# A change to a kernel

A Trainium2 kernel in Tile. Each change is traced through the code before it is run; then its result is given, and at the end why.

## The inputs

From the reference program:

~~~python
D_MODEL = 1024
BATCH = 1
SEQ = 256
DEPTH = 1
SB_HEADS = 8
SB_HEAD_DIM = 64
SB_WIDTH = SB_HEADS * SB_HEAD_DIM
SB_BLOCK = 128
GLA_HEADS = 4
GLA_DK = 64
GLA_DV = 128
GLA_KW = GLA_HEADS * GLA_DK
GLA_VW = GLA_HEADS * GLA_DV
GLA_RANK = 16
GLA_TAU = 16.0
GLA_CHUNK = 64
D_FF = 2816
CONV_WIDTH = 3
EPS = 1e-6
IN_SIZES = (SB_WIDTH, SB_WIDTH, SB_WIDTH,
            GLA_KW, GLA_KW, GLA_VW, GLA_VW,
            GLA_RANK,
            D_MODEL, D_MODEL)
IN_TOTAL = sum(IN_SIZES)
D_POOL = D_MODEL // 2
POOL_WINDOWS = (2, 4, 8, 16)
N_POOL_GROUPS = len(POOL_WINDOWS)
POOL_GROUP_DIM = D_POOL // N_POOL_GROUPS
V_HEAD_DIM = 64
N_HEADS = (D_MODEL // 2) // V_HEAD_DIM
D_ATTN = N_HEADS * V_HEAD_DIM
D_MIX = D_POOL + D_ATTN
QK_NOPE_DIM = 64
QK_ROPE_DIM = 32
QK_DIM = QK_NOPE_DIM + QK_ROPE_DIM
Q_LORA_RANK = D_MODEL // 4
KV_LORA_RANK = D_MODEL // 8
ROPE_THETA = 10000.0
Q_BLOCK = 128
D_IN_PROJ = D_POOL + Q_LORA_RANK + KV_LORA_RANK + QK_ROPE_DIM
N_EXPERTS = 32
def setup_inputs(seed=0):
    out = dict(first_inputs(seed))
    for name, value in second_inputs(seed + 1).items():
        if name != "x":
            out[name + "_2"] = value
    return out
def setup_inputs(seed=0):
    import zlib
    import numpy as np
    out = dict(_drawn_inputs(seed))
    spreads = {}
    factors = {'b_gate': 2.955, 'conv_b': 3.005, 'b_gate_up_2': 8.0, 'b_down_2': 8.0, 'b_router_2': 3.091}
    for name, (base, spread) in spreads.items():
        noise = np.random.default_rng([zlib.crc32(name.encode()), seed]).standard_normal(out[name].shape)
        drawn = base * np.exp(spread * noise) if base else spread * noise
        out[name] = __import__('jax').numpy.asarray(drawn.astype(out[name].dtype))
    for name, factor in factors.items():
        out[name] = (out[name] * factor).astype(out[name].dtype)
    return out
~~~

## The kernel

This version passes the check below. Parts that the changes do not touch are left out, as marked.

~~~python
from contextlib import ExitStack
import numpy as np
import concourse.bass as bass
import concourse.tile as tile
from concourse import mybir
F32 = mybir.dt.float32
F32R = mybir.dt.float32r
BF16 = mybir.dt.bfloat16
I32 = mybir.dt.int32
U32 = mybir.dt.uint32
AF = mybir.ActivationFunctionType
OP = mybir.AluOpType
AX = mybir.AxisListType
PSUM = bass.MemoryType.PSUM
PE = mybir.EngineType.PE
P = 128
T = 256
D = 1024
DC = 8
NF = 22
NE = 32
CAP = 64
EPS = 1e-6
NEG = -1.0e30
RING_A = 3
RING_B = 2
RING_X = 2
RING_C = 4
RING = RING_A + RING_B + RING_X + RING_C
EARLY = 3
QSCALE = 96.0 ** -0.5
ALPHA = 1.702
LIMIT = 7.0
VEC = {}
# ... lines 35 to 40 left out
NVEC = _n
CST = {}
# ... lines 43 to 47 left out
NCST = _n
# ... lines 49 to 60 left out
TWO_PI = 6.283185307179586
MAGIC = 12582912.0
PI_LO = 3.1415925
TWO_PI_PARTS = (6.28125, 0.0019350051879882812, 3.0199159795074593e-07)
W_IN_ORDER = (("gqk", 1536), ("gv", 2048), ("sbq", 0), ("sbk", 512), ("sbv", 1024), ("gr", 2560),
# ... lines 66 to 69 left out
    def put(name, v):
        (a, b), m = (CST[name], c) if name in CST else (CS1[name], c1)
        m[:, a:b] = v
    put("suf", np.where(i[:, None] >= i[None, :], -1.0, 0.0))
    same = (i[:, None] // 64) == (i[None, :] // 64)
# ... lines 75 to 99 left out
def layout(inp):
# ... lines 101 to 136 left out
    o["wo2"] = kp(a["w_out_2"][0])
    o["gf2"] = np.concatenate([col(a["g_ffn_norm_2"]), col(a["g_final_2"])], 1)
    o["wr"] = kp(a["w_router_2"][0])
    o["br"] = a["b_router_2"]
    wgu = a["w_gate_up_2"][0].reshape(NE, 2, 4, P, 2, D)
    wdn = a["w_down_2"][0].reshape(NE, 1, 2, 4, P, D)
    o["wexp"] = np.concatenate([wgu.transpose(0, 4, 1, 3, 2, 5).reshape(NE, 4, P, 4096),
                                wdn.transpose(0, 1, 2, 4, 3, 5).reshape(NE, 2, P, 4096)], 1)
    o["wexp"][NE - 1, 4:6] = wdn[NE - 1, 0].reshape(2, 4, P, 2, 512).transpose(3, 2, 0, 1, 4).reshape(2, P, 4096)
    o["bgu"] = a["b_gate_up_2"][0].reshape(NE, 4, 512).transpose(1, 0, 2).reshape(P, 512)
    o["bdn"] = a["b_down_2"][0]
    return {k: np.ascontiguousarray(v) for k, v in o.items()}
def build(nc, tc, a, out, dump=lambda name, ap: None, upto=99):
    ctx = ExitStack()
    mm = nc.tensor.matmul
# ... lines 152 to 155 left out
    with ctx:
        enter = ctx.enter_context
        enter(tc.manual_schedule(engines={PE, mybir.EngineType.SP}))
        cp = enter(tc.tile_pool(name="cp", bufs=1))
        ring = [enter(tc.tile_pool(name="ra", bufs=RING_A))] * RING_A
        rx = enter(tc.tile_pool(name="rx", bufs=RING_X))
        aux = enter(tc.tile_pool(name="aux", bufs=4, space=PSUM))
        front = ExitStack()
        fenter = front.enter_context
        mmp = fenter(tc.tile_pool(name="mm", bufs=4, space=PSUM))
        hls = [fenter(tc.tile_pool(name="hl", side="right", bufs=2))] * 2
        fc = fenter(tc.tile_pool(name="fc", side="right", bufs=1))
        rs = fenter(tc.tile_pool(name="rs", side="right", bufs=1))
        phase = ExitStack()
        ctx.push(phase)
        def table(name, after=None):
            phase.close()
            with tc.issue_after(after.ins) if after else ExitStack():
                pre = tc.keep_in_program_order(nc.scalar.preload_act_table_set(name))
            phase.enter_context(tc.issue_after(pre.ins if hasattr(pre, "ins") else pre))
        LNEXP = "natural_log_exp_and_others"
        table(LNEXP)
        def load(pool, name, shape, ap, rows=P):
            t = pool.tile(shape, F32, name=name)
            nc.sync.dma_start(out=t if rows == P else t[0:rows, :], in_=ap)
            return t
        def ring_tile():
            ring.append(ring.pop(0))
            return ring[-1].tile([P, 4096], F32, name="w")
        def wload(ap, n=4096):
            t = ring_tile()
            nc.sync.dma_start(out=t[:, :n], in_=ap)
            return t
        def eload(i):
            t = ring_tile()
            cuts = (0, 4096) if i < 6 * NE - 4 else (0, 2048, 4096) if i < 6 * NE - 1 else (0, 2048, 3072, 4096)
            for p, q in zip(cuts, cuts[1:]):
                nc.sync.dma_start(out=t[:, p:q], in_=a["wexp"][i // 6, i % 6, :, p:q])
            return t
        def bank(pool, name):
            return pool.tile([P, 512], F32, name=name)
        xs = ExitStack()
        hl0 = hls[0]
        hls.append(xs.enter_context(tc.tile_pool(name="hx", side="right", bufs=1)))
        def hl_tiles(shape, name=""):
            hls.append(hls.pop(0))
            return [hls[-1].tile(shape, F32R, name=name + n) for n in ("hi", "lo")]
        xhl = rx.tile([P, 4096], F32, name="w")
        halves = [xhl[:, i * 2048:(i + 1) * 2048].rearrange("p (k t) -> p k t", k=DC).bitcast(F32R) for i in range(2)]
        xsq = rx.tile([P, 4096], F32, name="w")
        xT, sq = (xsq[:, i * 2048:(i + 1) * 2048].rearrange("p (k t) -> p k t", k=DC) for i in range(2))
        vecs = load(fc, "vecs", [P, NVEC], a["vecs"])
        for c in range(2):
            nc.sync.dma_start(out=xT[:, 4 * c:4 * c + 4, :], in_=a["xT"][:, 4 * c:4 * c + 4, :])
        w0 = ring_tile()
        for p, q in ((0, 128), (128, 256), (256, 512)):
            nc.sync.dma_start(out=w0[:].rearrange("p (k n) -> p k n", k=DC)[:, :, p:q], in_=a["win"][0, :, :, p:q])
        cst2 = load(cp, "cst2", [P, NCS2], a["cst2"])
        gf2 = load(cp, "gf2", [P, 2 * DC], a["gf2"])
        cst1 = load(fc, "cst1", [P, NCS1], a["cst1"])
        def vec(name, j=0, n=1):
            s = VEC[name][0]
            return vecs[:, s + j:s + j + n]
        def const(name):
            (s, e), t = (CST[name], cst) if name in CST else (CS1[name], cst1)
            return t[:, s:e]
        def const2(name):
            s, e = CS2[name]
            return cst2[:, s:e]
        ident = const2("ident")
        ones = cp.tile([P, P], F32, name="ones")
        nc.vector.memset(ones, 1.0)
        def rstd(ps, n, name, y=None):
            u = rs.tile([P, T], F32, name="rs_u")
            l = rs.tile([P, T], F32, name="rs_l")
            if y is None:
                y = rs.tile([P, T], F32, name=name)
# ... lines 233 to 240 left out
        def split(src, n, name=""):
            hi, lo = hl_tiles([P, n], name)
            act(hi, src, AF.Copy)
            vtt(lo, src, hi[:].bitcast(F32), op=OP.subtract)
            return hi, lo
        def split3(src, k, n):
            hi, lo = hl_tiles([P, 1024])
            hv = hi[:].rearrange("p (k n) -> p k n", k=k)
            lv = lo[:].rearrange("p (k n) -> p k n", k=k)
            act(hv, src, AF.Copy)
            vtt(lv, src, hv.bitcast(F32), op=OP.subtract)
            return hv, lv
        def unit_b(ps, hv, lv, xh, xl, nk, k0=0, k1=None, start=True):
            ks = range(k0, nk if k1 is None else k1)
            for k in ks:
                mm(ps, hv[:, k, :], xh[:, k, :], start=start and k == 0, stop=False, skip_group_check=True)
                mm(ps, hv[:, k, :], xl[:, k, :], start=False, stop=False, skip_group_check=True)
            for k in ks:
                mm(ps, lv[:, k, :], xh[:, k, :], start=False, stop=k == nk - 1, skip_group_check=True)
# ... lines 260 to 300 left out
        def run(gen):
            for _ in gen:
                pass
        def fill(gens, n):
            for _ in range(n):
                while gens:
                    try:
                        next(gens[0])
                        break
                    except StopIteration:
                        gens.pop(0)
        def colsum(sq, nk, ps, start=True, stop=True):
            for k in range(nk):
                mm(ps, ones, sq[:, k, :], start=start and k == 0, stop=stop and k == nk - 1, skip_group_check=True)
# ... lines 315 to 323 left out
        ap1 = ats.enter_context(tc.tile_pool(name="ap1", side="right", bufs=1))
        tp = ats.enter_context(tc.tile_pool(name="tp", side="right", bufs=2))
        cst = load(ap1, "cst", [P, NCST], a["cst"])
        nones = ap1.tile([P, P], F32, name="nones")
# ... lines 328 to 331 left out
        def s2():
            return ap1.tile([P, 512], F32, name="s2", bufs=3)
        wt = {}
        for j, (name, _) in enumerate(W_IN_ORDER):
            wt[name] = (lambda j=j: wload(a["win"][j].rearrange("p k n -> p (k n)")))
        gqk = ap1.tile([P, 4, T], F32, name="gqk")
        gq, gk = gqk[:, 0:2, :], gqk[:, 2:4, :]
        vv = ap1.tile([P, 4, 512], F32, name="vv")
        gv, sbv = vv[:, 0:2, :], vv[:, 2:4, :]
        qk = ap1.tile([P, 8, T], F32, name="qk")
        sbq, sbk = qk[:, 0:4, :], qk[:, 4:8, :]
        gr = ap1.tile([P, 4, T], F32, name="gr")
        gates = ap1.tile([P, 16, T], F32, name="gates")
        r0 = rs.tile([P, T], F32, name="r")
        rcol = fc.tile([P, 2], F32, name="rcol")
        r0b = r0[:].unsqueeze(1).to_broadcast([P, 2, T])
        def ev_cols(dst, scale=None):
            def f(j, ps):
                o, i = dst[:, 2 * j:2 * j + 2, :], ps[:].rearrange("p (a t) -> p a t", a=2)
                if scale is None:
                    vtt(o, i, r0b, op=OP.mult)
                else:
                    stt(o, i, scale, r0b, op0=OP.mult, op1=OP.mult)
            return f
        def ev_gqk(j, ps):
            ev_cols((gq, gk)[j], (0.125, None)[j])(0, ps)
        def ev_rows(dst):
            def f(tt, ps):
                act(dst[:, tt, :], ps, AF.Copy, scale=rcol[:, tt:tt + 1])
            return f
        def later(f):
            yield from f()
# ... lines 364 to 371 left out
        wgs = tuple(ap1.tile([P, DC, 16], F32R, name=n) for n in ("wgh", "wgl"))
# ... lines 373 to 376 left out
        gaT = ap1.tile([16, T], F32, name="gaT")
        vtt(gaT, gaps[:16, :T], r0[0:16, :], op=OP.mult)
        rps = bank(aux, "aux")
        for tt in range(2):
# ... lines 381 to 395 left out
        for tt in range(2):
# ... lines 397 to 400 left out
        ls = ap1.tile([P, 2, 256], F32, name="ls")
# ... lines 402 to 412 left out
        cums = ap1.tile([P, 2, 4, 64], F32, name="ls")
# ... lines 414 to 416 left out
        qdki = ap1.tile([P, 4, T], F32, name="qdki")
        qd, ki = qdki[:, 0:2, :], qdki[:, 2:4, :]
        ke = ap1.tile([P, 2, T], F32, name="ke")
        fl = lambda t: (t if isinstance(t, bass.AP) else t[:]).rearrange("p k t -> p (k t)")
        dec = ap1.tile([P, 2, 4], F32, name="dec")
# ... lines 422 to 433 left out
        gm = ap1.tile([P, 1, 128], I32, name="gm")
        nc.vector.tensor_copy(gm[:, 0, :], const("glamask"))
        attT = ap1.tile([P, 2, 4, 128], F32, name="attT")
        nc.gpsimd.memset(attT, 0.0)
        kps = bank(aux, "aux")
        for tt in range(2):
# ... lines 440 to 450 left out
        ket = ap1.tile([P, 2, 2, 128], F32, name="ls")
# ... lines 452 to 467 left out
        S = ap1.tile([P, 3, 2, 128], F32, name="S")
# ... lines 469 to 474 left out
        og = [bank(aux, "aux") for _ in range(2)]
# ... lines 476 to 487 left out
        og_s = ap1.tile([P, 2, 2, T], F32, name="gqk")
        gsq = ap1.tile([P, 2, 512], F32, name="attT")
# ... lines 490 to 497 left out
        gl = ap1.tile([P, 2, 512], F32, name="qdki")
# ... lines 499 to 504 left out
        bmask = ap1.tile([P, 128], BF16, name="bmask")
        nc.vector.tensor_copy(bmask, const("sbmask"))
        bid = fc.tile([P, 128], BF16, name="bid")
        nc.vector.tensor_copy(bid, ident)
        sh = ap1.tile([P, 4, T], F32R, name="sh")
        sl = ap1.tile([P, 4, T], F32R, name="sl")
        fill(fillers, 5)
        def sb_z(h):
# ... lines 513 to 520 left out
            l = tp.tile([P, 512], F32, name="t1")[:, :384]
            sp = tp.tile([P, 512], F32, name="t2")[:, :384]
# ... lines 523 to 527 left out
        def sb_c(z, sp):
            suf = const("suf")
            mm(z[:, 0:256], suf, sp[:, 0:256], start=False, stop=False, skip_group_check=True)
            mm(z[:, 128:256], nones, sp[:, 256:384], start=False, stop=False, skip_group_check=True)
            mm(z[:, 256:384], suf, sp[:, 256:384], start=False, stop=True, skip_group_check=True)
            w = tp.tile([P, 512], F32, name="t3")[:, :384]
            act(w, z[:, :384], AF.Exp)
            return w
        def sb_o(h, w, ops):
            o = ops[(h % 2) * 64:(h % 2) * 64 + 64, 0:256]
            mm(o, sbv[:, 0, h * 64:(h + 1) * 64], w[:, 0:256], start=True, stop=False, skip_group_check=True)
            mm(o[:, 128:256], sbv[:, 1, h * 64:(h + 1) * 64], w[:, 256:384], start=False, stop=True,
               skip_group_check=True)
        def sb():
            for p in range(4):
                zz = [sb_z(2 * p + i) for i in range(2)]
                yield
                ww = [sb_c(*v) for v in zz]
                yield
                o = bank(mmp, "mm")
                for i in range(2):
                    sb_o(2 * p + i, ww[i], o)
                act(sh[:, p, :], o[:, :T], AF.Copy)
                vtt(sl[:, p, :], o[:, :T], sh[:, p, :].bitcast(F32), op=OP.subtract)
                yield
# ... lines 553 to 557 left out
        for i, _ in enumerate(sb()):
# ... lines 559 to 563 left out
        posi = ap1.tile([P, T], I32, name="posi")
        nc.gpsimd.dma_start(out=posi, in_=a["pos"].to_broadcast([P, T]))
        rope = const("rope")
        cs = fc.tile([P, T], F32, name="cs")
# ... lines 568 to 582 left out
        bg2 = fc.tile([P, 16], F32, name="bg2")
# ... lines 584 to 598 left out
        yh = ap1.tile([P, DC, T], F32R, name="vv")
        yl = ap1.tile([P, DC, T], F32R, name="qk")
        wv = [w[:].rearrange("p (k n) -> p k n", k=4) for w in wb]
        for c2 in range(4):
# ... lines 603 to 610 left out
            ya = tp.tile([P, 512], F32, name="t1")
            yb = tp.tile([P, 512], F32, name="t2")
# ... lines 613 to 624 left out
        def ev_out(t0):
            def f(j, ps):
# ... lines 627 to 631 left out
                q = tp.tile([P, 2, T], F32, name="t3")
# ... lines 633 to 642 left out
        def ffn_split(w, i):
            v = w[:].rearrange("p (k n) -> p k n", k=DC)
            return zip(*[split3(v[:, :, (2 * i + s) * 128:(2 * i + s + 1) * 128], DC, 128) for s in range(2)])
# ... lines 646 to 652 left out
        ring.extend([enter(tc.tile_pool(name="rb", side="left", bufs=RING_B))] * RING_B)
        tp = xs.enter_context(tc.tile_pool(name="fp", side="right", bufs=2))
        table("gelu_apprx_tanh_and_others")
        acc = [bank(aux, "aux") for _ in range(4)]
        apad = [tp.tile([P, T + 2], F32, name="apad%d" % i, bufs=1) for i in range(2)]
# ... lines 658 to 660 left out
        def ffn_pair(j, hv, lv):
# ... lines 662 to 666 left out
            g = tp.tile([P, T], F32, name="ffg")
            vtt(g, ps[:, T:2 * T], rf, op=OP.mult)
            b = tp.tile([P, T], F32, name="ffb")
# ... lines 670 to 674 left out
            hi = tp.tile([P, T], F32R, name="ffh", bufs=4)
            lo = tp.tile([P, T], F32R, name="ffl", bufs=4)
# ... lines 677 to 679 left out
        def ffn_out(k, hv, lv, cs=range(8), first=False, last=False):
            hi, lo = actq[k]
            for c in cs:
                o = acc[c // 2][:, (c % 2) * T:(c % 2 + 1) * T]
                w1 = hv[:, c * 128:(c + 1) * 128]
                w2 = lv[:, c * 128:(c + 1) * 128]
                mm(o, w1, hi, start=first and c % 2 == 0, stop=False, skip_group_check=True)
                mm(o, w1, lo, start=False, stop=False, skip_group_check=True)
                mm(o, w2, hi, start=False, stop=last, skip_group_check=True)
# ... lines 689 to 713 left out
        bX = enter(tc.tile_pool(name="bX", side="left", bufs=1))
        bx = ExitStack()
        b2x = bx.enter_context(tc.tile_pool(name="b2x", side="left", bufs=1))
        X = bX.tile([P, DC, T], F32, name="X")
        vh = b2x.tile([P, DC, T], F32R, name="vh")
        vl = b2x.tile([P, DC, T], F32R, name="vl")
        gfa = fc.tile([P, DC], F32, name="gfa")
# ... lines 721 to 729 left out
        for c2 in range(4):
            q = tp.tile([P, 2, 2, T], F32, name="nsq", bufs=2)
# ... lines 732 to 735 left out
            for i in range(2):
                q_ = tp.tile([P, T], F32, name=("ffh", "ffl")[i], bufs=4)
                vtt(q_, q[:, i, 0, :], q[:, i, 1, :], op=OP.add)
                sums.append(q_)
        y12 = b2x.tile([P, 2, T], F32, name="y12")
        r1, r12 = y12[:, 0, :], y12[:, 1, :]
        r12b = r12.unsqueeze(1).to_broadcast([P, 2, T])
        def norms():
# ... lines 744 to 747 left out
            u12 = tp.tile([P, 2, T], F32, name="u12", bufs=1)
            l12 = tp.tile([P, 2, T], F32, name="l12", bufs=1)
# ... lines 750 to 762 left out
        def ev_qkv(j, ps):
            if j == 0:
                vtt(qkv["qkl"][:, 0:2, :], ps[:].rearrange("p (a t) -> p a t", a=2), r12b, op=OP.mult)
            else:
                vtt(qkv["qkl"][:, 2, :], ps[:, 0:T], r12, op=OP.mult)
                vtt(qkv["kr"], ps[0:64, T:2 * T], r12[0:64, :], op=OP.mult)
# ... lines 769 to 775 left out
        b2 = front.enter_context(tc.tile_pool(name="b2", side="right", bufs=1))
        b3x = ExitStack()
        b3 = b3x.enter_context(tc.tile_pool(name="b3", side="right", bufs=1))
# ... lines 779 to 784 left out
        wexp = [eload(i) for i in range(RING - RING_C - 2)]
        qkl = qkv["qkl"] = b3.tile([P, 3, T], F32, name="qkl")
        krd = b3.tile([P, T], F32, name="kr")
        kr = qkv["kr"] = krd[0:64, :]
        run(head)
        upad = b2.tile([P, 4, T + 16], F32, name="pa")
        nc.gpsimd.memset(upad[:, :, 0:16], 0.0)
        def ev_u(j, ps):
            vtt(upad[:, 2 * j:2 * j + 2, 16:], ps[:].rearrange("p (a t) -> p a t", a=2), r12b, op=OP.mult)
        ufill = [tile_b(w2s[1], DC, vh, vl, ev_u)]
        fill(ufill, 2)
        q2 = b3.tile([P, 3, T], F32, name="diff")
# ... lines 797 to 800 left out
        ra = rb = b3.tile([P, 2, T], F32, name="pt")
# ... lines 802 to 815 left out
        ps = bank(mmp, "mm")
# ... lines 817 to 819 left out
        q4 = b2x.tile([P, 8, T], F32, name="vh")
        k4 = b2x.tile([P, 8, T], F32, name="vl")
        for i in range(2):
            nc.vector.tensor_copy(k4[64:128, 4 * i:4 * i + 4, :], krd[64:128, :].unsqueeze(1).to_broadcast([64, 4, T]))
        V = b3.tile([P, 2, 512], F32, name="V")
# ... lines 825 to 842 left out
        for tt in range(2):
# ... lines 844 to 846 left out
        sA = b2.tile([P, 4, T + 16], F32, name="pb")
        sB = b3.tile([P, 4, T + 16], F32, name="pc")
        W = T + 16
# ... lines 850 to 854 left out
        tmp = b3.tile([P, 4, 16], F32, name="ptmp")
        diff = b3.tile([P, 4, T], F32, name="diff")
        yp = b3.tile([P, 4, T], F32, name="pc")
# ... lines 858 to 863 left out
        q3 = b2.tile([P, 4, T], F32, name="pb")
        mh = b2.tile([P, DC, T], F32R, name="wq")
        ml = [b2.tile([P, 4, T], F32R, name=n) for n in ("wkv", "pa")]
# ... lines 867 to 888 left out
        bmla = b3.tile([P, 128], BF16, name="bmla")
        nc.vector.tensor_copy(bmla, const("mlamask"))
        prt = {}
        def mla_s(h):
# ... lines 893 to 897 left out
            mx = b3.tile([P, 2], F32, name="mx", bufs=3)
# ... lines 899 to 901 left out
            if h % 2 == 0:
                prt[0] = b3.tile([P, 2, 384], F32, name=("qkl", "diff")[(h // 2) % 2])
            pr = prt[0][:, h % 2, :]
            sm = b3.tile([P, 2], F32, name="sm", bufs=3)
# ... lines 906 to 911 left out
        def mla_t(h, pr):
            ps = bank(mmp, "mm")
            for i in range(3):
                nc.tensor.transpose(ps[:, i * 128:(i + 1) * 128], pr[:, i * 128:(i + 1) * 128], ident)
            pt = b3.tile([P, 384], F32, name=("pt", "wpool")[h % 2])
            nc.scalar.copy(pt, ps[:, 0:384])
            return pt
        def mla_o(p, pts):
            ops = bank(mmp, "mm")
            for st_ in range(2):
                for i in range(2):
                    h = 2 * p + i
                    o = ops[i * 64:i * 64 + 64, 128 * st_:256]
                    mm(o, V[:, st_, h * 64:(h + 1) * 64], pts[i][:, 256 * st_:256 + 128 * st_], start=st_ == 0,
                       stop=st_ == 1, skip_group_check=True)
            act(q3[:, p, :], ops[:, 0:T], AF.Square)
            act(mh[:, 4 + p, :], ops[:, 0:T], AF.Copy, scale=vec("out_attn", p))
            stt(ml[1][:, p, :], ops[:, 0:T], vec("out_attn", p), mh[:, 4 + p, :].bitcast(F32),
                op0=OP.mult, op1=OP.subtract)
# ... lines 931 to 945 left out
        def out_part(half, ys, first):
            for k in range(4):
                kc = 4 * half + k
                hi, lo = split(wo2[half][:, k * 1024:(k + 1) * 1024], 1024)
                for tt in range(2):
                    s_ = slice(tt * 128, (tt + 1) * 128)
                    for nh in range(2):
                        n_ = slice(nh * 512, (nh + 1) * 512)
                        for part in range(3):
                            mm(ys[tt][nh], ml[half][:, k, s_] if part == 1 else mh[:, kc, s_], (hi, hi, lo)[part][:, n_],
                               start=first and k == 0 and part == 0, stop=k == 3 and part == 2, skip_group_check=True)
                    yield
        def residual():
            for tt in range(2):
                for c in range(DC):
                    mm(yb[tt][c // 4][:, (c % 4) * 128:(c % 4 + 1) * 128], X[:, c, tt * 128:(tt + 1) * 128], ident,
                       start=c % 4 == 0, stop=False, skip_group_check=True)
                yield
        pm_ = pool_mix()
        hd = heads()
        res = residual()
        outp = [out_part(0, yb, False)]
        next(pm_)
        for step, _ in enumerate(hd):
# ... lines 970 to 974 left out
            if prs_done[0] and len(wexp) < RING - RING_C - 1:
                bx.close()
                ring[:0] = [enter(tc.tile_pool(name="rc", side="left", bufs=1))]
# ... lines 978 to 981 left out
        ring[:0] = [enter(tc.tile_pool(name="re", side="left", bufs=1))]
# ... lines 983 to 985 left out
        x2m = bX.tile([P, 2, D], F32, name="X")
        x2 = x2m
        for tt in range(2):
# ... lines 989 to 992 left out
        for _ in range(3):
            next(op1)
        sta = bank(mmp, "mm")
        for tt in range(2):
# ... lines 997 to 1000 left out
        rt_ = b2.tile([P, 2], F32, name="rt_")
# ... lines 1002 to 1004 left out
        for tt in range(2):
# ... lines 1006 to 1010 left out
        ring[:0] = [enter(tc.tile_pool(name="rd", side="left", bufs=RING_C - 2))] * (RING_C - 2)
        mo = enter(tc.tile_pool(name="mo", side="right", bufs=1))
        rt = ExitStack()
        rp = rt.enter_context(tc.tile_pool(name="rp", side="right", bufs=1))
        pm = rt.enter_context(tc.tile_pool(name="pm", bufs=4, space=PSUM))
# ... lines 1016 to 1020 left out
        def token_rstd(name, src, junk):
            ss = mo.tile([P, 2, 2], F32, name="ss")
# ... lines 1023 to 1025 left out
            u = mo.tile([P, 2], F32, name="tr_u")
            l = mo.tile([P, 2], F32, name="tr_l")
            r = mo.tile([P, 2], F32, name=name)
# ... lines 1029 to 1037 left out
        hT = rp.tile([P, 2, DC, 128], F32, name="hT")
        for tt in range(2):
# ... lines 1040 to 1046 left out
        y = [[bank(aux, "aux") for _ in range(2)] for _ in range(2)]
        def y_init(tt, nh):
            mm(y[tt][nh], ident, x2m[:, tt, nh * 512:(nh + 1) * 512], start=True, stop=False, skip_group_check=True)
        lt = bank(pm, "pm")
        for tt in range(2):
# ... lines 1052 to 1055 left out
        lts = rp.tile([P, T], F32, name="lts")
# ... lines 1057 to 1059 left out
        for tt in range(2):
# ... lines 1061 to 1063 left out
        rm = token_rstd("rm", lambda tt, nh: x2m[:, tt, nh * 512:(nh + 1) * 512],
                        rp.tile([P, 512], F32, name="junk"))
        lg = rp.tile([P, 2, NE], F32, name="lg")
        for tt in range(2):
            stt(lg[:, tt, :], lps[:, tt * NE:(tt + 1) * NE], rm[:, tt:tt + 1], br, op0=OP.mult, op1=OP.add)
        dump("lg", lg)
        mx = rp.tile([P, 2, 8], F32, name="rmx")
        ix = rp.tile([P, 2, 8], U32, name="rix")
        ixf = rp.tile([P, 2, 4], F32, name="rixf")
        g4 = rp.tile([P, 2, 4], F32, name="g4")
        gs = rp.tile([P, 2], F32, name="gs")
        for tt in range(2):
# ... lines 1076 to 1078 left out
        oh = rp.tile([P, 8, NE], F32, name="roh")
        og = rp.tile([P, 8, NE], F32, name="rog")
        flat8 = lambda t: t[:].rearrange("p a b -> p (a b)").unsqueeze(2).to_broadcast([P, 8, NE])
        vtt(oh, const2("iota32").unsqueeze(1).to_broadcast([P, 8, NE]), flat8(ixf), op=OP.is_equal)
        M = rp.tile([P, 2, NE], F32, name="M")
        G = mo.tile([P, 2, NE], F32, name="G")
        nc.vector.tensor_reduce(M, oh[:].rearrange("p (t k) e -> p t e k", t=2), axis=AX.X, op=OP.add)
        ps = bank(pm, "pm")
# ... lines 1087 to 1091 left out
        for tt in range(2):
            mm(tot[:, 0:32], ones, M[:, tt, :], start=tt == 0, stop=tt == 1)
        pos = mo.tile([P, 2, NE], F32, name="pos1")
# ... lines 1095 to 1097 left out
        def onehots(es, scale, name, block=0, pool=None, ts=nc.gpsimd.tensor_scalar):
            t = (pool or wk).tile([P, 2, len(es) * CAP], F32, name=name)
            for i, e in enumerate(es):
                for tt in range(2):
                    ts(t[:, tt, i * CAP:(i + 1) * CAP], iota[:, block * CAP:(block + 1) * CAP], pos[:, tt, e:e + 1],
                       scale(e, tt), op0=OP.is_equal, op1=OP.mult)
            return t
        def rcol(e, tt):
            return rm[:, tt:tt + 1]
        def gcol(e, tt):
            return G[:, tt, e:e + 1]
        first_oh = onehots([0, 1], rcol, "oh", pool=mo, ts=vts)
        for tt in range(2):
# ... lines 1111 to 1114 left out
        vtt(og, oh, flat8(g4), op=OP.mult)
        nc.vector.tensor_reduce(G, og[:].rearrange("p (t k) e -> p t e k", t=2), axis=AX.X, op=OP.add)
        cf = rp.tile([1, 3, NE], F32, name="cf")
        over = rp.tile([1, 8], F32, name="over")
        word = mo.tile([1, 8], I32, name="word")
# ... lines 1120 to 1127 left out
        wk = enter(tc.tile_pool(name="wk", side="right", bufs=1))
        pgu = enter(tc.tile_pool(name="pgu", bufs=1, space=PSUM))
        pg = enter(tc.tile_pool(name="pg", bufs=2, space=PSUM))
        def gather(xg, oh, n, part):
            per = 512 // n
            ps = bank(pg, "tr")
            for j in range(per):
                for tt in range(2):
                    c = part * per + j
                    mm(ps[:, j * n:(j + 1) * n], x2m[:, tt, c * 128:(c + 1) * 128], oh[:, tt, :], start=tt == 0,
                       stop=tt == 1)
            cs_ = slice(part * per, (part + 1) * per)
            vtt(xg[:, cs_, :], ps[:].rearrange("p (a b) -> p a b", a=per),
                gf2[:, cs_].unsqueeze(2).to_broadcast([P, per, n]), op=OP.mult)
        def scatter(og, ot):
            ops = bank(pg, "tr")
            for tt in range(2):
                nc.tensor.transpose(ops[:, tt * 128:(tt + 1) * 128], og[:, tt, :], ident)
            nc.scalar.copy(ot, ops[:, 0:T])
        def hidden(e, xg, wg, wu, um):
            gu = [bank(pgu, "g"), bank(pgu, "u")]
            for i, ws in enumerate((wg, wu)):
                for hf in range(2):
                    q = 32 * (2 * i + hf)
                    mm(gu[i][hf * 64:hf * 64 + 64, :], ident[q:q + 32, q + e:q + e + 1].to_broadcast([32, CAP]),
                       bgu[q:q + 32, :], start=True, stop=False, skip_group_check=True)
                for k in range(DC):
                    for hf in range(2):
                        mm(gu[i][hf * 64:hf * 64 + 64, :], xg[:, k, :],
                           ws[k // 4][:, (k % 4) * D + hf * 512:(k % 4) * D + (hf + 1) * 512],
                           start=False, stop=k == DC - 1, skip_group_check=True)
                t = wk.tile([P, 512], F32, name="sg")
                if i == 0:
                    vts(um, gu[0], LIMIT, None, op0=OP.min)
                    act(t, um, AF.Sigmoid, scale=ALPHA)
                    vtt(um, um, t, op=OP.mult)
                else:
                    vts(t, gu[1], LIMIT, -LIMIT, op0=OP.min, op1=OP.max)
                    stt(um, t, 1.0, um, op0=OP.add, op1=OP.mult)
        def turn(um, at=None):
            ps = bank(pg, "tr")
            for j in range(4):
                nc.tensor.transpose(ps[:, j * 128:(j + 1) * 128], um[:, j * 128:(j + 1) * 128], ident)
            if at is None:
                at = wk.tile([P, 4, 2, CAP], F32, name="sg")
            nc.scalar.copy(at[:], ps[:].rearrange("p (a b c) -> p a b c", a=4, b=2))
            return at
        def down(at, wd):
            ps = bank(pg, "tr")
            for k in range(DC):
                for dh in range(2):
                    mm(ps[dh * 64:dh * 64 + 64, :], at[:, k % 4, k // 4, :],
                       wd[k // 4][:, (k % 4) * D + dh * 512:(k % 4) * D + (dh + 1) * 512],
                       start=k == 0, stop=k == DC - 1, skip_group_check=True)
            return ps
        def down_half(at, wdh):
            ps = bank(pg, "tr")
            for k in range(DC):
                r_ = slice((k % 2) * 64, (k % 2) * 64 + 64)
                mm(ps[r_, :], at[:, k % 4, k // 4, :], wdh[:, k * 512:(k + 1) * 512], start=k < 2, stop=k >= DC - 2,
                   skip_group_check=True)
            return ps
        def over_if(e, block):
            w = words[2 * (block - 1) + e // 16]
            return tc.If(((w >> (e % 16)) & 1) > 0, preferred_fallthrough_block=False)
        def over_hidden(e, wg, wu, room, block):
            xg_ = room[:, 0:512].rearrange("p (k n) -> p k n", k=DC)
            gather(xg_, onehots([e], rcol, "og", block), CAP, 0)
            hidden(e, xg_, wg, wu, room[:, 512:1024])
        def over_down(e, wd, room, block):
            ot_, um_ = room[:, 0:T], room[:, 512:1024]
            scatter(onehots([e, e], gcol, "og", block), ot_)
            at_ = turn(um_)
            for dh, ps in enumerate(down_half(at_, w) for w in wd) if e == NE - 1 else ((None, down(at_, wd)),):
                nc.scalar.copy(um_, ps)
                for tt in range(2):
                    for d_ in range(2) if dh is None else (dh,):
                        r_ = slice(d_ * 64, d_ * 64 + 64) if dh is None else slice(0, 128)
                        mm(y[tt][d_], ot_[r_, tt * 128:(tt + 1) * 128], um_[r_, :], start=False, stop=False,
                           skip_group_check=True)
        def over_now(e, wg, wu, wd, name):
            with over_if(e, 1):
                room = wk.tile([P, 1024], F32, name=name)
                over_hidden(e, wg, wu, room, 1)
                over_down(e, wd, room, 1)
        def over_rest(e, wx, room, block):
            with over_if(e, block):
                for i in range(4):
                    nc.sync.dma_start(out=wx[i], in_=a["wexp"][e, i])
                over_hidden(e, wx[0:2], wx[2:4], room, block)
                for i in range(2):
                    nc.sync.dma_start(out=wx[i], in_=a["wexp"][e, 4 + i])
                over_down(e, wx[0:2], room, block)
                if block < 3:
                    over_rest(e, wx, room, block + 1)
        def combine(ot, ds, tt, rows=slice(0, 128), halves=(0, 1)):
            for dh in halves:
                mm(y[tt][dh], ot[rows, tt * 128:(tt + 1) * 128], ds[rows, dh * 512:(dh + 1) * 512], start=False,
                   stop=False, skip_group_check=True)
        def xg_tile():
            return wk.tile([P, DC, 2 * CAP], F32, name="xg")
        def ot_tile():
            return wk.tile([P, T], F32, name="ot", bufs=2)
        bdn = load(wk, "ds", [P, D], a["bdn"], rows=NE)
        gt = ot_tile()
        oh = first_oh
        xg = xg_tile()
        for part in range(2):
            gather(xg, oh, 2 * CAP, part)
        ot = ot_tile()
        pend = None
        for e in range(NE):
            while len(wexp) < 6 * e + 6:
                wexp.append(eload(len(wexp)))
            wg, wu, wd = (wexp[6 * e + 2 * i:6 * e + 2 * i + 2] for i in range(3))
            odd = e % 2
            um = wk.tile([P, 512], F32, name="um")
            if e == NE - 1:
                for nh in range(2):
                    ps = bank(pg, "tr")
                    for j in range(4):
                        mm(ps[:, j * 128:(j + 1) * 128], ones, diag[:, 4 * nh + j, :], start=True, stop=True)
                    nc.scalar.copy(gfin[:, nh * 512:(nh + 1) * 512], ps)
            if odd and e + 1 < NE:
                oh = onehots([e + 1, e + 2], rcol, "oh", pool=mo)
            hidden(e, xg[:, :, odd * CAP:(odd + 1) * CAP], wg, wu, um)
            if e == 0:
                ps = bank(pg, "tr")
                for tt in range(2):
                    nc.tensor.transpose(ps[0:NE, tt * 128:(tt + 1) * 128], G[:, tt, :], ident)
                nc.scalar.copy(gt[0:NE, :], ps[0:NE, 0:T])
                scatter(onehots([0, 1], gcol, "og"), ot)
                for tt in range(2):
                    for nh in range(2):
                        mm(y[tt][nh], gt[0:NE, tt * 128:(tt + 1) * 128], bdn[0:NE, nh * 512:(nh + 1) * 512], start=False, stop=False,
                           skip_group_check=True)
                first_words = nc.values_load_multi_w_load_instructions(word[:, 0:2], min_val=0, max_val=65535)[1]
            words = first_words
            if odd and e >= EARLY:
                over_now(e, wg, wu, wd, "xg")
            if odd:
                while len(wexp) < min(6 * e + 4 + RING, 6 * NE):
                    wexp.append(eload(len(wexp)))
            if e == 0:
                at = turn(um)
            elif not odd:
                combine(*pend, 0)
                if e < EARLY:
                    at = turn(um)
                combine(*pend, 1)
                if e >= EARLY:
                    over_now(e, wg, wu, wd, "ds")
                    at = turn(um)
            elif e + 1 < NE:
                xg = xg_tile()
                gather(xg, oh, 2 * CAP, 0)
                at = turn(um)
                gather(xg, oh, 2 * CAP, 1)
                ot_next = ot_tile()
                scatter(onehots([e + 1, e + 2], gcol, "og"), ot_next)
            else:
                combine(ot, ds, 0, slice(0, 64))
                at = turn(um, wk.tile([P, 4, 2, 2 * CAP], F32, name="xg")[:, :, :, 0:CAP])
                combine(ot, ds, 1, slice(0, 64))
                ot_last = ot_tile()
                scatter(onehots([e, e], gcol, "og"), ot_last)
            while len(wexp) < min(6 * e + 4 + RING, 6 * NE):
                wexp.append(eload(len(wexp)))
            if not odd:
                ds = wk.tile([P, D], F32, name="ds")
            if e < NE - 1:
                ps = down(at, wd)
                for dh in range(2):
                    nc.scalar.copy(ds[odd * 64:odd * 64 + 64, dh * 512:(dh + 1) * 512], ps[dh * 64:dh * 64 + 64, :])
            if e == NE - 2:
                spare = ring_tile()
                res = [[spare[:, (2 * tt + nh) * 512:(2 * tt + nh + 1) * 512] for nh in range(2)] for tt in range(2)]
                gfin = spare[:, 2048:3072]
                diag = spare[:, 3072:4096].rearrange("p (c n) -> p c n", c=DC)
                for c in range(DC):
                    nc.gpsimd.tensor_scalar(diag[:, c, :], ident, gf2[:, DC + c:DC + c + 1], None, op0=OP.mult)
                _, rest = nc.values_load_multi_w_load_instructions(word[:, 6:7], min_val=0, max_val=262143)
                with tc.If(rest[0] > 0, preferred_fallthrough_block=False):
                    _, words = nc.values_load_multi_w_load_instructions(word[:, 0:6], min_val=0, max_val=65535)
                    wx = [ring_tile() for _ in range(4)]
                    for x in range(NE):
                        over_rest(x, wx, spare[:, 0:1024], 1 if x < EARLY else 2)
            while len(wexp) < min(6 * e + 6 + RING, 6 * NE):
                wexp.append(eload(len(wexp)))
            if odd and e + 1 < NE:
                pend = (ot, ds)
                ot = ot_next
        ds = wk.tile([P, D], F32, name="ds")
        ss = mo.tile([P, 2, 2], F32, name="ss")
        junk = wk.tile([P, 512], F32, name="sg")
        table(LNEXP, nc.scalar.copy(ds[:, 0:512], down_half(at, wd[0])))
        ps = down_half(at, wd[1])
        nc.scalar.copy(ds[:, 512:768], ps[:, 0:256])
        nc.vector.tensor_copy(ds[:, 768:1024], ps[:, 256:512])
        for tt in range(2):
            combine(ot_last, ds, tt, halves=(0,))
            act(junk, y[tt][0], AF.Square, accum_out=ss[:, tt, 0:1])
            vtt(res[tt][0], y[tt][0], gfin[:, 0:512], op=OP.mult)
        for tt in range(2):
            combine(ot_last, ds, tt, halves=(1,))
        u, b, r, l = (mo.tile([P, 2], F32, name=n) for n in ("fin_u", "fin_b", "fin_r", "fin_l"))
        vts(b, ss[:, :, 0], 1.0 / D, EPS, op0=OP.mult, op1=OP.add)
        for tt in range(2):
            c = slice(tt, tt + 1)
            act(junk, y[tt][1], AF.Square, accum_out=ss[:, tt, 1:2])
            act(l[:, c], ss[:, tt, 1:2], AF.Ln, scale=1.0 / D, bias=b[:, c])
# ... lines 1339 to 1344 left out
        for tt in range(2):
            act(res[tt][0], res[tt][0], AF.Copy, scale=rf[tt])
            stt(res[tt][1], y[tt][1], rf[tt], gfin[:, 512:1024], op0=OP.mult, op1=OP.mult)
            for nh in range(2):
                nc.sync.dma_start(out=out[0, tt * 128:(tt + 1) * 128, nh * 512:(nh + 1) * 512], in_=res[tt][nh])
def kernel(**inputs):
    import concourse.bacc as _bacc
    from concourse.bass_utils import run_bass_kernel_spmd as _run
    nc = _bacc.Bacc("TRN2", target_bir_lowering=False, num_devices=1)
    arrays = layout(inputs)
    a = {k: nc.dram_tensor("in_" + k, v.shape, mybir.dt.from_np(v.dtype), kind="ExternalInput").ap()
         for k, v in arrays.items()}
    out = nc.dram_tensor("out_0", (1, T, D), F32, kind="ExternalOutput").ap()
    with tile.TileContext(nc) as tc:
        build(nc, tc, a, out)
    r = _run(nc, [{"in_" + k: v for k, v in arrays.items()}], core_ids=[0])
    return r.results[0]["out_0"]
~~~

## The check

Each version is built for the chip and then run in the instruction-level simulator with its race detector on. The run must end, and the outputs must be finite and agree with the reference within bounds. A version can fail by a data race, a semaphore race, a deadlock, NaN or inf, wrong values, a read of memory that it has not written, or a refusal by the build. The simulator fills memory that was never written with NaN and refuses most reads of bytes that still belong to an earlier tile. Tile gives a tile its slot at its first write; tiles of one tag take their slots in the order in which the code first writes them, while other ready work may be reordered; a deadlock over slots is found when the kernel is built. The race detector takes semaphore waits and drains, with what follows from them, as order. Queue order serves between TensorE's matmuls and transposes, except in the row-tile case below; on another engine it does not order a compute instruction's write after an earlier compute instruction's read, whatever the distance. It also counts as data races, when nothing orders them, two engines on one PSUM bank and 32-partition quadrant, reads included; two matmuls from different row tiles of one tiling mode into one bank and quadrant; and two Pool instructions in which different Q7 cores both read or both write the same 16 partitions, the cores being counted from each operand's start partition. A wait on an engine's compute instruction covers its earlier compute instructions. Most reads of SBUF or PSUM bytes last written under another tensor's name are refused, padding included.

## Change 1, to the kernel above

~~~diff
--- before.py
+++ after.py
@@ -186,9 +186,9 @@
             t = ring_tile()
             nc.sync.dma_start(out=t[:, :n], in_=ap)
             return t
-        def eload(i):
-            t = ring_tile()
-            cuts = (0, 4096) if i < 6 * NE - 4 else (0, 2048, 4096) if i < 6 * NE - 1 else (0, 2048, 3072, 4096)
+        def eload(i, t=None, cuts=(0, 4096)):
+            if t is None:
+                t = ring_tile()
             for p, q in zip(cuts, cuts[1:]):
                 nc.sync.dma_start(out=t[:, p:q], in_=a["wexp"][i // 6, i % 6, :, p:q])
             return t
@@ -1236,19 +1236,13 @@
             gather(xg, oh, 2 * CAP, part)
         ot = ot_tile()
         pend = None
-        for e in range(NE):
+        for e in range(NE - 2):
             while len(wexp) < 6 * e + 6:
                 wexp.append(eload(len(wexp)))
             wg, wu, wd = (wexp[6 * e + 2 * i:6 * e + 2 * i + 2] for i in range(3))
             odd = e % 2
             um = wk.tile([P, 512], F32, name="um")
-            if e == NE - 1:
-                for nh in range(2):
-                    ps = bank(pg, "tr")
-                    for j in range(4):
-                        mm(ps[:, j * 128:(j + 1) * 128], ones, diag[:, 4 * nh + j, :], start=True, stop=True)
-                    nc.scalar.copy(gfin[:, nh * 512:(nh + 1) * 512], ps)
-            if odd and e + 1 < NE:
+            if odd:
                 oh = onehots([e + 1, e + 2], rcol, "oh", pool=mo)
             hidden(e, xg[:, :, odd * CAP:(odd + 1) * CAP], wg, wu, um)
             if e == 0:
@@ -1266,7 +1260,7 @@
             if odd and e >= EARLY:
                 over_now(e, wg, wu, wd, "xg")
             if odd:
-                while len(wexp) < min(6 * e + 4 + RING, 6 * NE):
+                while len(wexp) < min(6 * e + 4 + RING, 6 * NE - 6):
                     wexp.append(eload(len(wexp)))
             if e == 0:
                 at = turn(um)
@@ -1278,58 +1272,79 @@
                 if e >= EARLY:
                     over_now(e, wg, wu, wd, "ds")
                     at = turn(um)
-            elif e + 1 < NE:
+            else:
                 xg = xg_tile()
                 gather(xg, oh, 2 * CAP, 0)
                 at = turn(um)
                 gather(xg, oh, 2 * CAP, 1)
                 ot_next = ot_tile()
                 scatter(onehots([e + 1, e + 2], gcol, "og"), ot_next)
-            else:
-                combine(ot, ds, 0, slice(0, 64))
-                at = turn(um, wk.tile([P, 4, 2, 2 * CAP], F32, name="xg")[:, :, :, 0:CAP])
-                combine(ot, ds, 1, slice(0, 64))
-                ot_last = ot_tile()
-                scatter(onehots([e, e], gcol, "og"), ot_last)
-            while len(wexp) < min(6 * e + 4 + RING, 6 * NE):
+            while len(wexp) < min(6 * e + 4 + RING, 6 * NE - 6):
                 wexp.append(eload(len(wexp)))
             if not odd:
                 ds = wk.tile([P, D], F32, name="ds")
-            if e < NE - 1:
-                ps = down(at, wd)
-                for dh in range(2):
-                    nc.scalar.copy(ds[odd * 64:odd * 64 + 64, dh * 512:(dh + 1) * 512], ps[dh * 64:dh * 64 + 64, :])
-            if e == NE - 2:
-                spare = ring_tile()
-                res = [[spare[:, (2 * tt + nh) * 512:(2 * tt + nh + 1) * 512] for nh in range(2)] for tt in range(2)]
-                gfin = spare[:, 2048:3072]
-                diag = spare[:, 3072:4096].rearrange("p (c n) -> p c n", c=DC)
-                for c in range(DC):
-                    nc.gpsimd.tensor_scalar(diag[:, c, :], ident, gf2[:, DC + c:DC + c + 1], None, op0=OP.mult)
-                _, rest = nc.values_load_multi_w_load_instructions(word[:, 6:7], min_val=0, max_val=262143)
-                with tc.If(rest[0] > 0, preferred_fallthrough_block=False):
-                    _, words = nc.values_load_multi_w_load_instructions(word[:, 0:6], min_val=0, max_val=65535)
-                    wx = [ring_tile() for _ in range(4)]
-                    for x in range(NE):
-                        over_rest(x, wx, spare[:, 0:1024], 1 if x < EARLY else 2)
-            while len(wexp) < min(6 * e + 6 + RING, 6 * NE):
+            ps = down(at, wd)
+            for dh in range(2):
+                nc.scalar.copy(ds[odd * 64:odd * 64 + 64, dh * 512:(dh + 1) * 512], ps[dh * 64:dh * 64 + 64, :])
+            while len(wexp) < min(6 * e + 6 + RING, 6 * NE - 6):
                 wexp.append(eload(len(wexp)))
-            if odd and e + 1 < NE:
+            if odd:
                 pend = (ot, ds)
                 ot = ot_next
+        spare = ring_tile()
+        res = [[spare[:, (2 * tt + nh) * 512:(2 * tt + nh + 1) * 512] for nh in range(2)] for tt in range(2)]
+        gfin = spare[:, 2048:3072]
+        diag = spare[:, 3072:4096].rearrange("p (c n) -> p c n", c=DC)
+        for c in range(DC):
+            nc.gpsimd.tensor_scalar(diag[:, c, :], ident, gf2[:, DC + c:DC + c + 1], None, op0=OP.mult)
+        wx = [ring_tile() for _ in range(4)]
+        _, rest = nc.values_load_multi_w_load_instructions(word[:, 6:7], min_val=0, max_val=262143)
+        with tc.If(rest[0] > 0, preferred_fallthrough_block=False):
+            words = nc.values_load_multi_w_load_instructions(word[:, 0:6], min_val=0, max_val=65535)[1]
+            for x in range(NE):
+                over_rest(x, wx, spare[:, 0:1024], 1 if x < EARLY else 2)
+        words = first_words
+        p, q = NE - 2, NE - 1
+        wgu = [wexp[6 * p:6 * p + 4]] + [[eload(6 * q + i) for i in range(2)]]
+        wgu[1] += [eload(6 * q + 2 + i, wx[i]) for i in range(2)]
+        wdp = [eload(6 * p + 4 + i, wx[2 + i]) for i in range(2)]
+        um = wk.tile([P, 512], F32, name="um")
+        hidden(p, xg[:, :, 0:CAP], wgu[0][0:2], wgu[0][2:4], um)
+        combine(*pend, 0)
+        combine(*pend, 1)
+        over_now(p, wgu[0][0:2], wgu[0][2:4], wdp, "ds")
+        atp = turn(um, spare[:, 0:512].rearrange("p (a b c) -> p a b c", a=4, b=2))
+        wdq = [eload(6 * q + 4, None, (0, 2048, 4096)), eload(6 * q + 5, None, (0, 2048, 3072, 4096))]
+        um = wk.tile([P, 512], F32, name="um")
+        hidden(q, xg[:, :, CAP:2 * CAP], wgu[1][0:2], wgu[1][2:4], um)
+        over_now(q, wgu[1][0:2], wgu[1][2:4], wdq, "xg")
+        atq = turn(um, wk.tile([P, 4, 2, 2 * CAP], F32, name="xg")[:, :, :, 0:CAP])
+        for nh in range(2):
+            ps = bank(pg, "tr")
+            for j in range(4):
+                mm(ps[:, j * 128:(j + 1) * 128], ones, diag[:, 4 * nh + j, :], start=True, stop=True)
+            nc.scalar.copy(gfin[:, nh * 512:(nh + 1) * 512], ps)
+        otq = ot_tile()
+        scatter(onehots([q, q], gcol, "og"), otq)
+        ds = wk.tile([P, D], F32, name="ds")
+        ps = down(atp, wdp)
+        for dh in range(2):
+            nc.scalar.copy(ds[0:64, dh * 512:(dh + 1) * 512], ps[dh * 64:dh * 64 + 64, :])
+        for tt in range(2):
+            combine(ot, ds, tt, slice(0, 64))
         ds = wk.tile([P, D], F32, name="ds")
         ss = mo.tile([P, 2, 2], F32, name="ss")
         junk = wk.tile([P, 512], F32, name="sg")
-        table(LNEXP, nc.scalar.copy(ds[:, 0:512], down_half(at, wd[0])))
-        ps = down_half(at, wd[1])
+        table(LNEXP, nc.scalar.copy(ds[:, 0:512], down_half(atq, wdq[0])))
+        ps = down_half(atq, wdq[1])
         nc.scalar.copy(ds[:, 512:768], ps[:, 0:256])
         nc.vector.tensor_copy(ds[:, 768:1024], ps[:, 256:512])
         for tt in range(2):
-            combine(ot_last, ds, tt, halves=(0,))
+            combine(otq, ds, tt, halves=(0,))
             act(junk, y[tt][0], AF.Square, accum_out=ss[:, tt, 0:1])
             vtt(res[tt][0], y[tt][0], gfin[:, 0:512], op=OP.mult)
         for tt in range(2):
-            combine(ot_last, ds, tt, halves=(1,))
+            combine(otq, ds, tt, halves=(1,))
         u, b, r, l = (mo.tile([P, 2], F32, name=n) for n in ("fin_u", "fin_b", "fin_r", "fin_l"))
         vts(b, ss[:, :, 0], 1.0 / D, EPS, op0=OP.mult, op1=OP.add)
         for tt in range(2):
~~~

### Trace

1. The diff, hunk by hunk.
- `eload(i, t=None, cuts=(0, 4096))`: may now load into a given tile; ring tag "w" is otherwise used as before.
- `for e in range(NE - 2)`: loop trips 0..29; the `gfin` matmuls leave the loop.
- The three `while` limits change from `6 * NE` to `6 * NE - 6`, so `wexp` stops at 186 entries, indices 0..185.
- The last-expert branch and the e == NE-2 block leave the loop.
- After the loop: `spare`, `diag`, four `wx` tiles from the ring, and the `If` over `over_rest`.
- New tail for p = 30 and q = 31: loads into ring tiles and `wx`, two `hidden`, two `over_now`, `atp` in `spare[:, 0:512]`, `atq` in tag "xg", `otq`, two `ds`.
- The last lines use `atq`, `wdq`, `otq`.

2. Expert operands. For p, `xg[:, :, 0:CAP]` and `ot` rows 0:64 come from e = 29, where `onehots([e + 1, e + 2], ...)` names 30 and 31, so both halves belong to the right experts. For q, `otq` is built from `[q, q]`, which gives 128 rows, and `down_half` puts even k in rows 0:64 and odd k in 64:128. `combine(otq, ds, tt, halves=...)` therefore adds both partial sums. The arithmetic is consistent.

3. `spare` sharing. `room` is `spare[:, 0:1024]`, `gfin` is 2048:3072, `diag` is 3072:4096. `atp` takes 0:512 after the `If`, and `res` writes 0:2048 only after `down(atp, wdp)` in the data flow. `at[:]` on the view is the form the old last branch already used on a slice, shaped [P, 4, 2, 64]. No overlap of live data is found here; every use goes through the one tile `spare`, so Tile records the dependencies.

4. Small tags. `over_now(p, ..., "ds")` comes after both `combine(*pend, ...)`, the last readers of the e = 29 `ds`. `over_now(q, ..., "xg")` comes after `hidden(q, xg...)`, the last reader of `xg`. "ot" has two slots: the pending `ot`, the 30/31 `ot`, then `otq`; the first is finished at the `combine(*pend, 1)` line before `otq` is written. "um" is rewritten for q after `turn(um, ...)` for p. These tags drain in order.

5. Ring state after the loop. RING = 3 + 2 + 2 + 4 = 11. At e = 0 the limits give 15 and then 17. At e = 15 they give 6*15+4+11 = 105 and then 107. At e = 29 they give min(189, 186) = 186 and then min(191, 186) = 186. So tiles 180..185 of expert 30 are all loaded, 184 and 185 included.
- `spare` is the next ring tile and takes the place of 175.
- `wx[0..3]` take the places of 176, 177, 178, 179, that is `wu` and `wd` of expert 29.
All of those are finished after `hidden(29)`, `over_now(29)` and `down(29)`. The eleven slots now hold 180..185, `spare`, and four `wx`.

6. `wx` first written inside the `If`. `over_rest` writes `wx[i]` by DMA; later `eload(6 * q + 2 + i, wx[i])` writes the same tiles outside. Is any byte read before it is written? Outside the `If`, both halves of the use write whole [P, 4096] ranges (cuts 0, 4096) before `hidden(q)` or the down product reads them. The reads are covered either way.

7. The tail loads, in SP order, since `manual_schedule(engines={PE, ... SP})` keeps SP in the written order:
- (a) `eload(186)` into a new ring tile;
- (b) `eload(187)` into a new ring tile;
- (c) `eload(188)`, `eload(189)` into `wx[0]`, `wx[1]`;
- (d) `wdp = [eload(6 * p + 4 + i, wx[2 + i]) for i in range(2)]`, which loads 184 and 185 again into `wx[2]`, `wx[3]`;
- (e) `wdq`: two more ring tiles.
Counting ring steps from `wexp[0]`: 186 is `spare`, 187..190 are `wx`, (a) is step 191 and (b) is step 192. Eleven back are steps 180 and 181, which are `wgu[0][0]` and `wgu[0][1]`, the `wg` pair of expert p.

8. When are tiles 180 and 181 released? `hidden(p, xg[:, :, 0:CAP], wgu[0][0:2], ...)` reads them, and so does `over_now(p, wgu[0][0:2], wgu[0][2:4], wdp, "ds")` through `over_hidden`. A release depends on all accessors, so it falls after that `If` block. That same block calls `over_down(e, wd, room, 1)` with `wd = wdp`, whose `down(at_, wd)` reads `wx[2]` and `wx[3]` as written by (d). So the block depends on (d), (d) stands behind (a) and (b) on SP, and (b) needs a slot that is freed only behind the block. An `If` is scheduled as one unit, so its `over_hidden` cannot finish early to release the pair.

9. Can (a) or (b) find another slot? A ring place is a pool, not a fixed slot. The old copies `wexp[184]` and `wexp[185]` are written and then read by nobody in the new code, so their slots become free early. They help only if they belong to the same pools as steps 191 and 192.
The printed pool setup: `ra` 3, `rb` 2, `rx` 2, then `rc` bufs=1, `re` bufs=1, and `rd` 2, each put at the front of `ring`. Five expert tiles are loaded before `rc` is entered, under `len(wexp) < RING - RING_C - 1`, which is 6, so `rc` naturally serves index 5 and `re` index 6. The loads between those insertions are left out; this mapping fits the counts.
With it, 180 mod 11 = 4 and 181 mod 11 = 5: tile 181 is in `rc`, 182 in `re`. Step 191 might find the slot of 185 if the pools agree. Step 192 asks `rc`, whose only slot holds 181. That slot is not 184's or 185's, so (b) stays blocked.

10. Does the data make the overflow block skippable? The slot question is settled by the accessors when the kernel is scheduled, not by the value of `word`. Both the release and the dependence on `wdp` are recorded whether or not the branch is taken. PE is also kept in order, so `over_now(p)` cannot be passed by later PE work. Had 184 and 185 not been loaded in the loop, the ring would have stood two places earlier, and (a) and (b) would have asked for the places of 178 and 179, which expert 29 has finished with. The limit `6 * NE - 6` is what moves them onto live tiles.

11. Remaining places, briefly. `wdq` would take the places of 182 and 183, again after `over_now(p)`, but it is written after that block, so it closes no cycle. `words = first_words` restores the block-1 words before `over_if(e, 1)`. The `gfin` matmuls read `diag`, written by Pool before the `If`.

12. Weighing. Steps 2, 3, 4 and 6 give no wrong value or unwritten read. Steps 7 to 9 give a cycle: the load of tile 187 waits for the release of 181, which waits for `over_now(p)`, which waits for the `wdp` loads queued behind tile 187 on SP. The left-out ring loads are the only reservation. The forecast is a slot deadlock, found at build.

Verdict before the run: it deadlocks (chance of passing: 7 in 100).

### Result

The version deadlocked.

~~~text
DeadlockException: Deadlock detected!
Tile w_20806 (needed by I-20807, InstDMACopy from kernel.py::193) is waiting for a slot of tag 'w' (without tag= or offset=, a tile's tag is its name) of pool 'ra' (bufs=3); all of that tag's slots are held by w_11722, w_11999, w_12000.
If the tiles on a line above must be live at the same time, raise bufs= for their tag or give some of them another tag.
  line 1373, in kernel: with tile.TileContext(nc) as tc:
~~~

## Trying a fix

Steps 7, 8 and 10 find it. The message fits load (a) already: in `ra`, `w_11999` and `w_12000` are likely `wx[2]` and `wx[3]`, `w_11722` tile 180, and `w_20806` step 191. All three `6 * NE - 6` limits must become `6 * NE - 8`.

~~~diff
--- before.py
+++ after.py
@@ -1261,5 +1261,5 @@
                 over_now(e, wg, wu, wd, "xg")
             if odd:
-                while len(wexp) < min(6 * e + 4 + RING, 6 * NE - 6):
+                while len(wexp) < min(6 * e + 4 + RING, 6 * NE - 8):
                     wexp.append(eload(len(wexp)))
             if e == 0:
@@ -1280,5 +1280,5 @@
                 ot_next = ot_tile()
                 scatter(onehots([e + 1, e + 2], gcol, "og"), ot_next)
-            while len(wexp) < min(6 * e + 4 + RING, 6 * NE - 6):
+            while len(wexp) < min(6 * e + 4 + RING, 6 * NE - 8):
                 wexp.append(eload(len(wexp)))
             if not odd:
@@ -1287,5 +1287,5 @@
             for dh in range(2):
                 nc.scalar.copy(ds[odd * 64:odd * 64 + 64, dh * 512:(dh + 1) * 512], ps[dh * 64:dh * 64 + 64, :])
-            while len(wexp) < min(6 * e + 6 + RING, 6 * NE - 6):
+            while len(wexp) < min(6 * e + 6 + RING, 6 * NE - 8):
                 wexp.append(eload(len(wexp)))
             if odd:
~~~

The loop now loads 0 to 183. `spare` follows 173, `wx` follows 174 to 177, and the loads of 186 and 187 follow 178 and 179, all finished by expert 29. `wdp` is then queued behind no live slot; `wdq` follows 180 and 181 after `over_now(p)`. No space is added. The main risk is a fault in the tail that the build error hid; the printed dependencies show none. Chance of passing: 88 in 100.

The patched version passed the check.

The run confirms that the three limits together break the cycle and that no second fault waited behind it; it was not run on a chip. No hunk was tested alone. "must become" holds for this repair only. Matching the holders to places was likely, as it rests on left-out lines. The patch cures the fault for the check, adds no order, and gives up just two early loads, 184 and 185, that nothing read.

## Why change 1 failed

A ring tile gets its slot only when a slot of its pool is free, and a release waits for every accessor, a whole `If` block included. So that last reader may not depend on a load queued later on SP, which `manual_schedule` keeps in written order. Before the change the loop loaded expert 30's down weights in ring order, ahead of any load that took a place of its tiles. Change 1 makes `over_now(p, ...)` read `wdp`, whose loads stand on SP behind the loads of 186 and 187, and those ask for the places of 180 and 181, which the same block still reads.

On a chip. The build stops while the instructions are being ordered, so no program exists and nothing reaches a chip.

The trace in hindsight. The forecast was right. Steps 7, 8 and 10 decided it; step 10 also named the limit and the places of 178 and 179, which the patched version uses.

Step 12 draws the cycle through tiles 187 and 181. By step 9's mapping that wait exists too, but the message names pool 'ra', while 187 would ask `rc`, so the reported load is likely 186, one earlier on SP. Step 9 left open whether step 191 could find the slot of 185, if the pools agreed; if the reported load is 186, it could not, as no 'ra' slot was free. The mapping of step 9 rested on left-out lines, though the message fits it.

To carry over. When a change to a prefetch limit, to the ring tiles taken or to the order of loads moves ring positions, count which live tile each later load must wait for, then check whether that tile's last reader also needs a load queued later on the same in-order DMA queue.
